# A change to a kernel

A Trainium2 kernel in raw Bass. Each change is traced through the code before it is run; then its result is given, and at the end why.

## The inputs

From the reference program:

~~~python
D_MODEL = 2048
BATCH = 1
SEQ = 256
DEPTH = 1
D_FF = 5632
CONV_WIDTH = 1024
CONV_K = 3
N_HEADS = 16
N_KV = 4
GROUP = N_HEADS // N_KV
HEAD_DIM = 64
ATTN_WIDTH = N_HEADS * HEAD_DIM
MIX_WIDTH = CONV_WIDTH + ATTN_WIDTH
KV_WIDTH = N_KV * HEAD_DIM
CMP_BLOCK = 32
CMP_STRIDE = 16
CMP_HIDDEN = 256
SLC_BLOCK = 64
SLC_TOPK = 16
N_LOCAL = 2
WINDOW = 512
Q_BLOCK = 128
N_GATES = 3
ROPE_THETA = 10000.0
EPS = 1e-6
NEG = -1e30
FORCE = 1e9
IN_WIDTH = 3 * CONV_WIDTH + ATTN_WIDTH + 6 * KV_WIDTH + N_GATES * N_HEADS
kernel_name = "hybrid_conv_nsa_macaron"
_drawn_inputs = setup_inputs
def setup_inputs(seed: int = 0) -> dict:
    key = jax.random.key(seed)
    ks = jax.random.split(key, 24)
    f32 = jnp.float32
    nrm = lambda k, shape, scale: (jax.random.normal(k, shape, f32) * scale)
    gain = lambda k, n: 1.0 + 0.02 * jax.random.normal(k, (DEPTH, n), f32)
    L = DEPTH
    return {
        "x": jax.random.normal(ks[0], (BATCH, SEQ, D_MODEL), f32),
        "ffn1_norm": gain(ks[1], D_MODEL),
        "ffn1_wg": nrm(ks[2], (L, D_MODEL, D_FF), D_MODEL ** -0.5),
        "ffn1_wu": nrm(ks[3], (L, D_MODEL, D_FF), D_MODEL ** -0.5),
        "ffn1_wd": nrm(ks[4], (L, D_FF, D_MODEL), D_FF ** -0.5),
        "mix_norm": gain(ks[5], D_MODEL),
        "w_in": nrm(ks[6], (L, D_MODEL, IN_WIDTH), D_MODEL ** -0.5),
        "conv_w": nrm(ks[7], (L, CONV_K, CONV_WIDTH), CONV_K ** -0.5),
        "cmp_k_w1": nrm(ks[8], (L, CMP_BLOCK, HEAD_DIM, CMP_HIDDEN), (CMP_BLOCK * HEAD_DIM) ** -0.5),
        "cmp_k_w2": nrm(ks[9], (L, CMP_HIDDEN, HEAD_DIM), CMP_HIDDEN ** -0.5),
        "cmp_k_pe": nrm(ks[10], (L, CMP_BLOCK, HEAD_DIM), 0.1),
        "cmp_v_w1": nrm(ks[11], (L, CMP_BLOCK, HEAD_DIM, CMP_HIDDEN), (CMP_BLOCK * HEAD_DIM) ** -0.5),
        "cmp_v_w2": nrm(ks[12], (L, CMP_HIDDEN, HEAD_DIM), CMP_HIDDEN ** -0.5),
        "cmp_v_pe": nrm(ks[13], (L, CMP_BLOCK, HEAD_DIM), 0.1),
        "conv_out_norm": gain(ks[14], CONV_WIDTH),
        "attn_out_norm": gain(ks[15], ATTN_WIDTH),
        "w_out": nrm(ks[16], (L, MIX_WIDTH, D_MODEL), MIX_WIDTH ** -0.5),
        "ffn2_norm": gain(ks[17], D_MODEL),
        "ffn2_wg": nrm(ks[18], (L, D_MODEL, D_FF), D_MODEL ** -0.5),
        "ffn2_wu": nrm(ks[19], (L, D_MODEL, D_FF), D_MODEL ** -0.5),
        "ffn2_wd": nrm(ks[20], (L, D_FF, D_MODEL), D_FF ** -0.5),
        "final_norm": 1.0 + 0.02 * jax.random.normal(ks[21], (D_MODEL,), f32),
    }
def setup_inputs(seed=0):
    import zlib
    import numpy as np
    out = dict(_drawn_inputs(seed))
    spreads = {}
    factors = {'ffn1_norm': 5.03,
     'cmp_k_pe': 5.458,
     'conv_out_norm': 5.827,
     'attn_out_norm': 5.85,
     'ffn2_norm': 8.0,
     'final_norm': 2.747}
    for name, (base, spread) in spreads.items():
        noise = np.random.default_rng([zlib.crc32(name.encode()), seed]).standard_normal(out[name].shape)
        drawn = base * np.exp(spread * noise) if base else spread * noise
        out[name] = __import__('jax').numpy.asarray(drawn.astype(out[name].dtype))
    for name, factor in factors.items():
        out[name] = (out[name] * factor).astype(out[name].dtype)
    return out
~~~

## The kernel

This version passes the check below. Parts that the changes do not touch are left out, as marked.

~~~python
import concourse.bass as bass
from concourse import mybir
from contextlib import ExitStack
F32 = mybir.dt.float32
F32R = mybir.dt.float32r
BF16 = mybir.dt.bfloat16
ALU = mybir.AluOpType
ACT = mybir.ActivationFunctionType
AX = mybir.AxisListType
P = 128
TOK = 256
NT = TOK // P
DM = 2048
FF = 5632
CH = 512
KD = DM // P
KF = FF // P
NFC = FF // CH
NDC = DM // CH
GK = 2
SLOTS = 4
CONV = 1024
CT = CONV // P
HEADS, KV, GRP, HD = 16, 4, 4, 64
CMP_BLOCK, CMP_STRIDE, CMP_HID = 32, 16, 256
NCMP = (TOK - CMP_BLOCK) // CMP_STRIDE + 1
NCP = 16
SQ = 32
QB = P // SQ
EPS = 1e-6
BIG = 1e30
JD = KD // GK
JF = KF // GK
JH = CT // GK
FFN_GROUPS = 2 * NFC * JD + NDC * JF
# ... lines 36 to 42 stand in the diff
CHUNK = [(GATE, 0), (GATE, 1), (GATE, 4), (GATE, 5), (GATE, 6), (PAIR, 2), (PAIR2, 2), (GATE, 7),
         (UP, 0), (UP, 1), (PAIR, 3), (PAIR2, 3), (UP, 4), (UP, 5), (UP, 6), (UP, 7)]
CHUNK3 = [(GATE, 0), (GATE, 4), (GATE, 5), (GATE, 6), (PAIR, 1), (PAIR2, 1), (GATE, 7), (UP, 0),
          (PAIR, 2), (PAIR2, 2), (UP, 4), (UP, 5), (PAIR, 3), (PAIR2, 3), (UP, 6), (UP, 7)]
THREE = (2, 4, 5, 6, 8, 10)
LATE = (0,) + THREE
H_QUAD = {1: 0, 2: 1, 3: 2}
PAIRS = 2
def chunk_table(n):
    return FIRST if n == 0 else CHUNK3 if n in THREE else CHUNK
def chunk_pairs(n):
    return [p for p, (kind, _) in enumerate(chunk_table(n)) if kind == PAIR]
LEFT, RIGHT = GATE, UP
HALF0 = [(LEFT, 0), (LEFT, 2), (LEFT, 4), (LEFT, 6), (LEFT, 8), (PAIR, 1), (PAIR2, 1), (LEFT, 9),
         (RIGHT, 0), (RIGHT, 2), (PAIR, 3), (PAIR2, 3), (RIGHT, 4), (RIGHT, 6), (PAIR, 5), (PAIR2, 5),
# ... lines 58 to 65 stand in the diff
HALF = [len(DOWN[part][0]) for part in range(2)]
def down_job(part):
    return [(h, p, kind, q) for h in range(NDC // 2) for p, (kind, q) in enumerate(DOWN[part][h])]
def chunk_slot(n):
    return CHUNK_SLOTS * n + (len(down_job(0)) if n >= PART0[1] else 0)
def down_slot(part, h=0):
    return chunk_slot(PART0[part] + PARTN[part] - 1) + CHUNK_SLOTS + h * HALF[part]
def left_end(part, h):
    return max(p for p, (kind, _) in enumerate(DOWN[part][h]) if kind in (LEFT, PAIR2)) + 1
def last_pair(part, h):
    return max(p for p, (kind, _) in enumerate(DOWN[part][h]) if kind == PAIR)
def left_steps(part):
    table = {}
    for h in range(NDC // 2):
        for k in range(5):
            at = h * HALF[part] + left_end(part, h) + 2 + k
            table.setdefault(min(at, 2 * HALF[1] - 1) if part else at, []).append((h, k))
    return table
def pairs():
    slots, jobs = [], []
    for part in range(2):
        for n in range(PART0[part], PART0[part] + PARTN[part]):
            slots += [chunk_slot(n) + p for p in chunk_pairs(n)]
            jobs.append(n)
        for h in range(NDC // 2):
            slots += [down_slot(part, h) + p for p, (kind, _) in enumerate(DOWN[part][h]) if kind == PAIR]
            jobs.append(("down", part, h))
    return slots, jobs
PAIR_SLOTS, PAIR_JOBS = pairs()
def pair_no(f, c):
    return f * len(PAIR_SLOTS) + PAIR_SLOTS.index(c - FFN0[f])
def job_no(f, key):
# ... lines 98 to 105 stand in the diff
MIX0 = FFN_GROUPS
N_IN = 11
# ... lines 108 to 115 stand in the diff
    order += k_slots[:1]
    for j in range(JD):
        order += [(("cmp",), j)] + k_slots[3 * j // 2 + 1:3 * (j + 1) // 2 + 1]
    order += k_slots[3 * JD // 2 + 1:]
    order += [(("in", jb), j) for jb in range(KW + 1, N_IN) for j in range(JD)]
    for half in range(2):
        order += [(("out", n), 2 * half + j) for n in ((1, 0) if half == 0 else (0, 1)) for j in range(JH // 2)]
    order += [(("out", n), j) for n in range(2, 2 * NDC) for j in range(JH)]
    return order
MIX_ORDER = mixer_order()
AT = {key: MIX0 + n for n, key in enumerate(MIX_ORDER)}
FFN0 = [0, MIX0 + len(MIX_ORDER)]
END = FFN0[1] + FFN_GROUPS
OUT0 = AT[("out", 1), 0]
# ... lines 130 to 160 left out
def mixer_banks():
# ... lines 162 to 168 left out
    for m in range(TICKS):
        if output_at(m) is not None:
            uses.append((("O", output_at(m)), 5))
        if fill_at(m) is not None:
# ... lines 173 to 184 left out
def count(c, i=None, per=0):
    return c if i is None else i * per + c
def build_program(nc, a, out):
# ... lines 188 to 226 left out
    raw = sb("raw", [P, SLOTS, GK, CH])
    w_hi = sb("w_hi", [P, SLOTS, GK, CH], F32R)
    w_lo = sb("w_lo", [P, SLOTS, GK, CH], F32R)
# ... lines 230 to 238 left out
    guT_hi = sb("guT_hi", [P, 4 * PARTN[0], TOK], F32R)
    guT_lo = sb("guT_lo", [P, 4 * PARTN[0], TOK], F32R)
# ... lines 241 to 243 left out
    gs_hi = sb("gs_hi", [P, QUADS[0], 4, P], F32R)
    gs_at = at[0]
    gs_lo = sb("gs_lo", [P, QUADS[0], 4, P], F32R)
# ... lines 247 to 257 left out
    gs = sb("gs", [P, QUADS[0], 4, P])
# ... lines 259 to 339 left out
    with ctx:
        ps = ctx.enter_context(nc.psum_tensor("ps", [P, 8, CH], F32))
        sem = lambda n: ctx.enter_context(nc.semaphore(n))
# ... lines 343 to 375 left out
        gu_hi = sem("gu_hi")
        gu_lo = sem("gu_lo")
        resid_done = sem("resid_done")
        t1_ready = sem("t1_ready")
        t2_ready = sem("t2_ready")
        t_ready = sem("t_ready")
        t_hi_ready = sem("t_hi_ready")
        hs_full = sem("hs_full")
        hs1_ready = sem("hs1_ready")
        hs2_ready = sem("hs2_ready")
        hs_ready = sem("hs_ready")
        hs_hi_ready = sem("hs_hi_ready")
        hs_lo_ready = sem("hs_lo_ready")
        gs1_ready = sem("gs1_ready")
# ... lines 390 to 395 stand in the diff
        prod1_copied = sem("prod1_copied")
        prod_free = sem("prod_free")
        prod_used = sem("prod_used")
        gate_added = sem("gate_added")
        left_read = sem("left_read")
        left_added = sem("left_added")
        right_read = sem("right_read")
        t_lo_ready = sem("t_lo_ready")
        pair_done = sem("pair_done")
        proj_done = sem("proj_done")
        q_roped = sem("q_roped")
        kvd_ready = sem("kvd_ready")
        ks_roped = sem("ks_roped")
        pads_zero = sem("pads_zero")
# ... lines 410 to 458 left out
        act_step = sem("act_step")
        dve_step = sem("dve_step")
        def landed_value(c, i=None, per=0):
            extra = sum(AT[("cmp",), j] <= c and AT[("cmp",), j] % SLOTS == c % SLOTS for j in range(JD))
# ... lines 463 to 467 left out
        def _(sp):
            def load(c, src, halves=None):
# ... lines 470 to 475 left out
                if halves is None:
# ... lines 477 to 487 left out
            def ffn(f):
                c0 = FFN0[f]
                for p, (kind, q) in enumerate(FIRST):
# ... lines 491 to 494 left out
                    else:
                        w = wg[f] if kind in (GATE, PAIR) else wu[f]
                        load(c0 + p, w[:, GK * q:GK * q + GK, 0:CH])
                for part in range(2):
                    first = max(PART0[part], 1)
                    chunks = PART0[part] + PARTN[part] - first
                    c = c0 + chunk_slot(first)
                    for n in range(first, first + chunks):
                        for p, (kind, q) in enumerate(chunk_table(n)):
                            w = wg[f] if kind in (GATE, PAIR) else wu[f]
                            load(c0 + chunk_slot(n) + p, w[:, GK * q:GK * q + GK, n * CH:n * CH + CH])
                    c = c0 + down_slot(part)
                    for g, (h, p, kind, q) in enumerate(down_job(part)):
                        n = 2 * h + (kind in (RIGHT, PAIR2))
                        if f == part == 1 and h == 0 and kind == RIGHT and q == 0:
                            sp.wait_ge(group_done, c)
                            sp.dma_start(g_fin[:, :], a["final_norm"].partition_broadcast(P)).then_inc(g_fin_landed, 16)
                        k = 4 * PART0[part] + GK * q
                        load(c + g, wd[f][:, k:k + GK, n * CH:n * CH + CH])
            ffn(0)
            for (job, j), c in AT.items():
                if c in PARK_AT:
                    n, t = divmod(PARK_AT.index(c), NT)
# ... lines 518 to 520 left out
                if c in BACK_AT:
                    n, t = divmod(BACK_AT.index(c), NT)
# ... lines 523 to 526 left out
                k = slice(GK * j, GK * j + GK)
# ... lines 528 to 531 left out
                else:
                    half, n = divmod(job[1], NDC)
                    k = GK * (JH + j if half else CONV_K_ORDER[j])
                    load(c, w_out[:, k:k + GK, n * CH:(n + 1) * CH])
# ... lines 536 to 543 left out
        def _(pool):
# ... lines 545 to 567 left out
            def gu_blocks(f, n, i=None):
                pool.wait_ge(gu_squares, count(NFC * f + n + 1, i, 1))
# ... lines 570 to 574 left out
            def ffn(f):
                with pool.Fori(0, NFC - 1) as i:
                    gu_blocks(f, 0, i)
                gu_blocks(f, NFC - 1)
# ... lines 579 to 608 left out
        def _(pe):
            mm = nc.tensor.matmul
            def group(c, i, per, hi, lo, k, banks, first, last, tiles=range(NT), signal=group_done, opened=(), skip=False):
                pe.wait_ge(lo_ready, count(c + 1, i, per))
                s = c % SLOTS
                for kk in range(GK):
                    for t, bank in enumerate(banks):
# ... lines 616 to 623 left out
                        ins = mm(o, x_lo, w_hi[:, s, kk, :], start=False, stop=last and kk == GK - 1,
                                 skip_group_check=skip)
                if signal is not None:
                    ins.then_inc(signal, 1)
            def seven_products(f, c, hi, lo, k, s_hi, s_lo, job, first, last, i=None, opens=None, hold=None):
                s = c % SLOTS
                x = lambda kk, t: (hi[:, k + kk, t * P:t * P + P], lo[:, k + kk, t * P:t * P + P])
                sm = lambda n: (s_hi[:, n - 1, :], s_lo[:, n - 1, :])
                w = lambda u, kk: (w_hi[:, s + u, kk, :], w_lo[:, s + u, kk, :])
                d = lambda n: (wt_hi[:, n, :], wt_lo[:, n, :])
                def product(bank, left, right, start=False, stop=False):
                    o, (x_hi, x_lo), (y_hi, y_lo) = ps[:, bank, :], left, right
                    mm(o, x_hi, y_hi, start=start, stop=False, skip_group_check=True)
                    mm(o, x_hi, y_lo, start=False, stop=False, skip_group_check=True)
                    return mm(o, x_lo, y_hi, start=False, stop=stop, skip_group_check=True)
                no = pair_no(f, c)
                pe.wait_ge(lo_ready, count(c + 1, i, CHUNK_SLOTS))
                if first and job:
                    pe.wait_ge(prod_free, count(job, i, 1))
                product(PROD1, x(0, 0), w(0, 0), first, last)
                product(0, x(1, 0), w(0, 1), stop=last).then_inc(group_done, 1)
                pe.wait_ge(t_lo_ready, count(2 * no + 1, i, 2 * PAIRS))
                product(PROD5, sm(1), d(T1), first, last)
                if hold is not None:
                    hold()
                product(PROD7, sm(3), d(T3), first, last)
                pe.wait_ge(lo_ready, count(c + 2, i, CHUNK_SLOTS))
                product(2, sm(4), w(1, 1), start=first if opens is None else opens).then_inc(group_done, 1)
                pe.wait_ge(t_lo_ready, count(2 * no + 2, i, 2 * PAIRS))
                product(PROD6, sm(2), d(T2), first, last)
                product(1, x(1, 1), d(T4), stop=last).then_inc(pair_done, 1)
            def compressed_group(c, j):
                pe.wait_ge(lo_ready, c + 1)
                s = c % SLOTS
                for kk in range(GK):
                    for v in range(2):
                        o = ps[:, 4 + v, 0:CMP_HID]
                        b = blk_st[:, GK * j + kk, v, :, :].rearrange("p s n -> p (s n)")
                        cols = slice(v * CMP_HID, (v + 1) * CMP_HID)
                        mm(o, b, w_hi[:, s, kk, cols], start=j == 0 and kk == 0, stop=False)
                        ins = mm(o, b, w_lo[:, s, kk, cols], start=False, stop=j == JD - 1 and kk == GK - 1)
                ins.then_inc(group_done, 1)
            def job(c, n, hi, lo, pair, i=None, per=0, after={}, before={}, ends=True, start=0):
                for j in range(start, n):
                    for f in before.get(j, ()):
                        f()
                    group(c + j, i, per, hi, lo, GK * j, [2 * pair, 2 * pair + 1], j == 0, ends and j == n - 1)
# ... lines 671 to 679 left out
            def x_transposes(which, n):
                if which == 0:
                    pe.wait_ge(x_landed[n], 16)
                else:
                    pe.wait_ge(resid_done, resid(R_FFN1B if which == 1 else R_ATT, n))
                    if which == 1 and n < 2:
                        pe.wait_ge(prod_free, job_no(0, ("down", 1, n)) + 1)
# ... lines 687 to 703 left out
            def first_group():
                for kk in range(GK):
# ... lines 706 to 727 left out
            def ffn(f):
# ... lines 729 to 737 left out
                for p, (kind, q) in enumerate(FIRST):
# ... lines 739 to 749 left out
                    if kind == PAIR:
                        first = p == chunk_pairs(0)[0]
                        seven_products(f, c + p, hT_hi, hT_lo, GK * q, hs_hi[:, H_QUAD[q], :, :],
                                       hs_lo[:, H_QUAD[q], :, :], job_no(f, 0), first, not first, opens=False,
                                       hold=(lambda: pe.wait_ge(vecs_ready, 2)) if f == 0 and first else None)
                    elif kind in (GATE, UP) and (f or p):
                        group(c + p, None, 0, hT_hi, hT_lo, GK * q, [2 * kind, 2 * kind + 1], q == 0,
# ... lines 757 to 763 left out
                def chunk(n, i=None):
                    c = FFN0[f] + chunk_slot(n)
                    if n == PART0[1]:
                        pe.wait_ge(left_read, 4 * (2 * f + 1))
                    else:
                        pe.wait_ge(silu_done, count(2 * (NFC * f + n), i, 2))
                    at_ = chunk_pairs(n)
                    for p, (kind, q) in enumerate(chunk_table(n)):
                        if n == THREE[0] and p == at_[0]:
                            pe.wait_ge(hs_lo_ready, 2 * f + 2)
                        if p == at_[0]:
                            if n == PART0[1]:
                                pe.wait_ge(right_read, NT * (2 * f + 2))
                            else:
                                pe.wait_ge(gu_done, count(2 * (NFC * f + n), i, 2))
                        if kind == PAIR:
                            h = H_QUAD[q]
                            seven_products(f, c + p, hT_hi, hT_lo, GK * q, hs_hi[:, h, :, :], hs_lo[:, h, :, :],
                                           job_no(f, n), p == at_[0], p == at_[-1], i)
                        elif kind in (GATE, UP):
                            group(c + p, i, CHUNK_SLOTS, hT_hi, hT_lo, GK * q, [2 * kind, 2 * kind + 1], q == 0,
                                  kind == UP and p == len(CHUNK) - 1, opened=(0,) if kind == UP else (), skip=True)
                def down(part):
                    c = FFN0[f] + down_slot(part)
                    chunks_done = NFC * f + PART0[part] + PARTN[part]
                    at_ = [[p for p, (kind, _) in enumerate(table) if kind == PAIR] for table in DOWN[part]]
                    order = down_job(part)
                    late = [g for g, (_, _, _, q) in enumerate(order) if q >= 2 * PARTN[part] - 2][0]
                    pe.wait_ge(silu_done, 2 * chunks_done)
                    pe.wait_ge(gu_lo, chunks_done - 1)
                    for g, (h, p, kind, q) in enumerate(order):
                        if g == late:
# ... lines 796 to 801 stand in the diff
                            elif h:
                                pe.wait_ge(resid_done, resid(R_FFN2B if f else R_FFN1B, 1))
                                if f == 0:
                                    for b in range(2):
                                        pe.wait_ge(free[4 + b], operand_use(1, b, 0) + 1)
                            else:
                                pe.wait_ge(gu_done, 2 * chunks_done)
# ... lines 809 to 816 stand in the diff
                                  kind == RIGHT and p == HALF[part] - 1, opened=(0,) if kind == RIGHT else (),
                                  skip=True)
                        if f == 0 and part == 1 and g in (X0_AT, len(order) - 1):
                            x_transposes(1, int(g > X0_AT))
                    if f == part == 1:
                        tail = [(c + g, job_[3]) for g, job_ in enumerate(order)][-SLOTS:]
                        for t in range(NT):
                            for c1, q in tail:
                                ends = c1 == END - 1
                                signal = group_done if t == NT - 1 else first_tile_done if ends else None
                                group(c1, None, 0, guT_hi, guT_lo, GK * q, [2, 3], False, ends, tiles=[t],
                                      signal=signal, skip=True)
                for n in range(1, PARTN[0]):
                    chunk(n)
                down(0)
                for n in range(PART0[1], NFC):
                    chunk(n)
                down(1)
# ... lines 835 to 923 left out
            def tick(m):
                if output_at(m) is not None:
                    weighted_values(output_at(m))
                if fill_at(m) is not None:
# ... lines 928 to 1002 left out
            def mixer():
# ... lines 1004 to 1032 left out
                for (job, j), c in AT.items():
                    n = job[-1]
                    if job[0] == "in":
# ... lines 1036 to 1044 left out
                        group(c, None, 0, hT_hi, hT_lo, GK * j, banks, j == 0, j == JD - 1)
# ... lines 1046 to 1051 left out
                    else:
# ... lines 1053 to 1064 left out
                        group(c, None, 0, hi, lo, GK * k, [2 * (n % 2), 2 * (n % 2) + 1], j == 0, j == JH - 1)
# ... lines 1066 to 1074 left out
        def _(act):
# ... lines 1076 to 1104 left out
            def scaled_operand(dst, tile0, vec0, banks):
                for b, (bank, n) in enumerate(banks):
# ... lines 1107 to 1112 left out
            def x_operand(which, n, b=None):
                vec0 = (V_FFN1, V_MIX, V_FFN2)[which]
                for b in range(2) if b is None else (b,):
# ... lines 1116 to 1137 left out
            def slot(f, c, kind, i=None):
                if kind == PAIR2:
                    hi_pair2(c, i)
                    wt_high(f, c - 1, 1, i)
                else:
                    hi(c, i, CHUNK_SLOTS)
                    if kind == PAIR:
                        wt_high(f, c, 0, i)
            def product1_copy(f, key, last, i=None):
                job = job_no(f, key)
# ... lines 1148 to 1155 left out
            def silu(f, n, i=None, tiles=range(NT)):
                if n == 0:
                    act.wait_ge(rs_done, (RS_FFN2 if f else RS_FFN1) + 1)
                else:
                    act.wait_ge(gu_squares, count(NFC * f + n, i, 1))
                for t in tiles:
                    act.wait_ge(gate_added, count(2 * (NFC * f + n) + t + 1, i, 2))
                    act.activation(gu[:, t, :], ps[:, t, :], ACT.Silu,
                                   scale=rs[:, RS_FFN2 if f else RS_FFN1, t:t + 1]).then_inc(silu_done, 1)
            def late_silu(f, n, t):
                if t == 0:
                    product1_copy(f, n, FFN0[f] + chunk_slot(n) + chunk_pairs(n)[-1])
                silu(f, n, tiles=(t,))
            def gu_operand(f, n, i=None):
                act.wait_ge(gu_moved, count(16 * QB * QB * (NFC * f + n + 1), i, 16 * QB * QB))
                part = int(n >= PART0[1])
                k = 4 * (n - PART0[part])
                dst = guT_hi[:, k:k + 4, :] if i is None else guT_hi[:, bass.ds(i * 4 + k, 4), :]
                act.activation(dst.rearrange("p k (g s) -> p k g s", s=SQ),
# ... lines 1175 to 1181 stand in the diff
                        "p q s t -> p (q s) t") for buf in (gs_hi, gs)]
                    act.activation(dst, src, ACT.Copy).then_inc(gs_hi_ready, 1)
            def ffn(f):
                c = FFN0[f]
                phase = RS_FFN2 if f else RS_FFN1
                if f == 0:
                    def x_ready(n):
                        act.wait_ge(x_landed[n], 16)
                        if n == 0:
                            act.wait_ge(x_half_landed, 16)
                            act.wait_ge(warm_done, 2)
                    sq = [lambda n=n: square(RS_FFN1, n, lambda: x_ready(n)) for n in range(NDC)]
                    op = [lambda n=n: x_operand(0, n) for n in range(NDC)]
# ... lines 1195 to 1201 left out
                for p, (kind, _) in enumerate(FIRST):
# ... lines 1203 to 1206 left out
                def chunk(n, i=None):
                    c = FFN0[f] + chunk_slot(n)
                    gu_at = 9 if n in THREE else 12
                    for p, (kind, _) in enumerate(chunk_table(n)):
                        slot(f, c + p, kind, i)
                        if n - 1 in LATE and n != PART0[1] and p < NT:
# ... lines 1213 to 1217 left out
                        if n != PART0[1]:
                            if p == gu_at:
                                gu_operand(f, n - 1, i)
                            if p == gu_at + 1:
                                gs_high(n - 1, quad_no(f, n - 1), i)
                        if n == PART0[1] and p == 0:
                            product1_copy(f, ("down", 0, 1), c - HALF[0] + last_pair(0, 1))
                        if p == 14 and n not in LATE:
                            product1_copy(f, n, c + chunk_pairs(n)[-1], i)
                        if p == 15 and n not in LATE:
                            silu(f, n, i, tiles=(0,))
                def down(part):
                    c = FFN0[f] + down_slot(part)
                    n_last = PART0[part] + PARTN[part] - 1
                    copies = {h * HALF[part] + left_end(part, h) + 2: h for h in range(NDC // 2)}
                    for g, (h, p, kind, _) in enumerate(down_job(part)):
                        slot(f, c + g, kind)
                        if n_last in LATE and g < NT:
# ... lines 1236 to 1246 stand in the diff
                                x_operand(1, 0)
                for n in range(1, PARTN[0]):
                    chunk(n)
                down(0)
                for n in range(PART0[1], NFC):
                    chunk(n)
                down(1)
            def projected(jb):
                act.wait_ge(group_done, done("in", jb))
                if jb == 0:
                    act.wait_ge(rs_done, RS_MIX + 1)
                if jb == CB_UP:
                    act.wait_ge(blk_lo_ready, 2)
                if jb == CC_LO:
                    act.wait_ge(u_ready, 2)
                for t in range(NT):
# ... lines 1263 to 1270 left out
                    else:
                        buf, half = {KC: (p_kvc, 0), CC_UP: (p_cc, 0), CH_UP: (p_h, 1), CB_UP: (p_b, 1),
                                     CC_LO: (p_cc, 0), CB_LO: (p_b, 0)}[jb]
                        dst = buf[:, t, half * CH:half * CH + CH]
# ... lines 1275 to 1418 left out
            def mixer():
# ... lines 1420 to 1431 left out
                for m in range(TICKS):
                    if output_at(m) is not None:
# ... lines 1434 to 1439 left out
                for n, c in enumerate((14, 15, 16, 18)):
# ... lines 1441 to 1445 left out
                for n, c in enumerate((30, 31, 36, 37)):
                    put(at(c), lambda n=n: q_operand(n))
                for n, c in enumerate((43, 44, 52, 53)):
# ... lines 1449 to 1451 left out
                for n, c in enumerate((46, 48, 55, 56)):
# ... lines 1453 to 1475 left out
                for m in range(TICKS):
                    if fill_at(m) is not None:
# ... lines 1478 to 1515 left out
        def _(dve):
# ... lines 1517 to 1523 left out
            def lo(c, i=None, per=0):
                dve.wait_ge(hi_ready, count(c + 1, i, per))
                s = c % SLOTS
                tt(w_lo[:, s, :, :], raw[:, s, :, :], w_hi[:, s, :, :].bitcast(F32),
                   ALU.subtract).then_inc(lo_ready, 1)
            def first_operands():
                for kk in range(2):
                    dve.wait_ge((first_hi, operand_hi)[kk], 1)
                    stt(out=hT_lo[:, kk, :], in0=ps[:, 2 + 2 * kk, kk * TOK:kk * TOK + TOK],
                        scalar=vecs[:, V_FFN1 + kk:V_FFN1 + kk + 1], in1=hT_hi[:, kk, :].bitcast(F32),
                        op0=ALU.mult, op1=ALU.subtract).then_inc((first_lo, free[4])[kk], 1)
                    dve.wait_ge((first_hi, hi_ready)[kk], 2 - kk)
                    tt(w_lo[:, 0, kk, :], raw[:, 0, kk, :], w_hi[:, 0, kk, :].bitcast(F32),
                       ALU.subtract).then_inc((first_lo, lo_ready)[kk], 1)
# ... lines 1538 to 1543 left out
            def scaled_operand(hi_t, lo_t, tile0, vec0, banks, op0):
                for b, bank in enumerate(banks):
                    dve.wait_ge(operand_hi, op0 + b + 1)
                    for kk in range(2):
                        k = tile0 + 2 * b + kk
                        ins = stt(out=lo_t[:, k, :], in0=ps[:, bank, kk * TOK:kk * TOK + TOK],
                                  scalar=vecs[:, vec0 + k:vec0 + k + 1], in1=hi_t[:, k, :].bitcast(F32),
                                  op0=ALU.mult, op1=ALU.subtract)
                    ins.then_inc(free[bank], 1)
            def x_operand(which, n, b=None):
                vec0 = (V_FFN1, V_MIX, V_FFN2)[which]
                for b in range(2) if b is None else (b,):
# ... lines 1556 to 1569 left out
            def weight_sums(f, c, i=None):
# ... lines 1571 to 1576 left out
                tt(wt[:, T1:T3 + 1, :], w[:, 2, :].unsqueeze(1).to_broadcast([P, 2, CH]), w[:, 0::3, :],
                   ALU.subtract).then_inc(t1_ready, 1)
                dve.wait_ge(t1_ready, count(no + 1, i, PAIRS))
                tt(wt[:, T2, :], w[:, 3, :], wt[:, T1, :], ALU.subtract).then_inc(t2_ready, 1)
                dve.wait_ge(t2_ready, count(no + 1, i, PAIRS))
                tt(wt[:, T4, :], w[:, 1, :], wt[:, T2, :], ALU.subtract).then_inc(t_ready, 1)
            def wt_low(f, c, half, i=None):
                dve.wait_ge(t_hi_ready, count(2 * pair_no(f, c) + half + 1, i, 2 * PAIRS))
                sl = slice(2 * half, 2 * half + 2)
                tt(wt_lo[:, sl, :], wt[:, sl, :], wt_hi[:, sl, :].bitcast(F32),
                   ALU.subtract).then_inc(t_lo_ready, 1)
            def slot(f, c, kind, i=None):
                if kind == PAIR2:
                    s = c % SLOTS
                    dve.wait_ge(hi_ready, count(c + 1, i, CHUNK_SLOTS))
                    tt(w_lo[:, s, 1, :], raw[:, s, 1, :], w_hi[:, s, 1, :].bitcast(F32),
                       ALU.subtract).then_inc(lo_ready, 1)
                    wt_low(f, c - 1, 1, i)
                else:
                    lo(c, i, CHUNK_SLOTS)
                    if kind == PAIR:
                        weight_sums(f, c, i)
                        wt_low(f, c, 0, i)
            def h_sums(f, late, step):
# ... lines 1601 to 1605 left out
                if step == 0:
                    for b in range(2):
                        dve.wait_ge(free[4 + b], operand_use(2 if f else 0, b, 1) + 1)
                    pick = lambda buf: buf[:, k0:k0 + 2 * quads, :].rearrange("p (q r) t -> p q r t", q=quads)
# ... lines 1610 to 1612 left out
                    tt(o(3), block_(1, 0), block_(0, 0), ALU.subtract)
                else:
                    dve.wait_ge(hs1_ready, no)
                    tt(o(2), o(1), block_(0, 0), ALU.subtract).then_inc(hs2_ready, 1)
                    dve.wait_ge(hs2_ready, no)
                    tt(o(4), block_(0, 1), o(2), ALU.subtract).then_inc(hs_ready, 1)
            def hs_low(f, late):
                sl = slice(0, 1) if late else slice(1, 3)
                dve.wait_ge(hs_hi_ready, 2 * f + late + 1)
                tt(hs_lo[:, sl, :, :], hs[:, sl, :, :], hs_hi[:, sl, :, :].bitcast(F32),
                   ALU.subtract).then_inc(hs_lo_ready, 1)
            def product_sums(f, key, i=None):
                no = count(job_no(f, key) + 1, i, 1)
# ... lines 1626 to 1629 left out
            def right_sums(f, key, i=None):
                no = count(job_no(f, key) + 1, i, 1)
# ... lines 1632 to 1634 left out
            def gate_products(f, n, i=None):
                dve.wait_ge(prod1_copied, count(job_no(f, n) + 1, i, 1))
# ... lines 1637 to 1639 left out
            def up_products(f, n, i=None):
                dve.wait_ge(group_done, count(FFN0[f] + chunk_slot(n) + CHUNK_SLOTS, i, CHUNK_SLOTS))
                dve.wait_ge(prod_free, count(job_no(f, n) + 1, i, 1))
                tt(ps[:, 2:4, :], ps[:, 2:4, :], z[:, :, :], ALU.add).then_inc(prod_used, 1)
                dve.wait_ge(prod_used, count(job_no(f, n) + 1, i, 1))
            def left_residual(f, part, h, step):
                key = ("down", part, h)
                job = job_no(f, key)
# ... lines 1648 to 1677 left out
                    dve.wait_ge(prod_used, job + 1)
                    if part == 1:
                        dve.sem_inc(resid_done, NT)
            def right_residual(f, h):
                dve.wait_ge(group_done, FFN0[f] + down_slot(0, h) + HALF[0])
                cols = slice((2 * h + 1) * CH, (2 * h + 2) * CH)
                for t in range(NT):
                    stt(out=x[:, t, cols], in0=ps[:, 2 + t, :], scalar=0.5, in1=x[:, t, cols], op0=ALU.mult,
                        op1=ALU.add).then_inc(right_read, 1)
                dve.wait_ge(right_read, NT * (2 * f + h + 1))
            def up(f, n, i=None):
                dve.wait_ge(silu_done, count(2 * (NFC * f + n + 1), i, 2))
                for t in range(NT):
# ... lines 1691 to 1697 stand in the diff
                if quad is not None:
                    dve.wait_ge(gu_moved, count(16 * QB * QB * (NFC * f + n + 1), i, 16 * QB * QB))
                    _, buf, _ = gs_parts(n, i)
                    o = lambda m: buf[:, m - 1, :].rearrange("p (a s) -> p a s", s=SQ)
                    src = lambda t, kk: gu_raw[:, t, :, (2 + kk) * SQ:(3 + kk) * SQ]
                    tt(o(1), src(1, 0), src(1, 1), ALU.add).then_inc(gs1_ready, 1)
                    tt(o(3), src(1, 0), src(0, 0), ALU.subtract)
                    dve.wait_ge(gs1_ready, count(quad + 1, i, 1))
                    tt(o(2), o(1), src(0, 0), ALU.subtract).then_inc(gs2_ready, 1)
                    dve.wait_ge(gs2_ready, count(quad + 1, i, 1))
                    tt(o(4), src(0, 1), o(2), ALU.subtract).then_inc(gs_ready, 1)
            def gu_operand(f, n, quad, i=None):
                dve.wait_ge(gu_hi, count(NFC * f + n + 1, i, 1))
                k = 4 * (n - PART0[int(n >= PART0[1])])
                sl = slice(k, k + 4) if i is None else bass.ds(i * 4 + k, 4)
                split = lambda u: u.rearrange("p k (g s) -> p k g s", s=SQ)
                ins = tt(split(guT_lo[:, sl, :]), gu_raw[:, :, :, :].rearrange("p t a (k s) -> p k (t a) s", s=SQ),
                         split(guT_hi[:, sl, :].bitcast(F32)), ALU.subtract)
                if quad is None:
                    ins.then_inc(gu_lo, 1)
            def gs_low(n, quad, i=None):
# ... lines 1719 to 1725 stand in the diff
                    ins = nc.vector.transpose(gu_sq[:, t, :].rearrange("p (c k s) -> p c k s", c=QB, s=SQ),
                                              gu[:, t, :].rearrange("p (k c s) -> p c k s", c=QB, s=SQ))
                ins.then_inc(gu_squares, 1)
            def residual(n, done, pair, scale):
                dve.wait_ge(group_done, done)
                for t in range(NT):
                    xs = x[:, t, n * CH:n * CH + CH]
                    stt(out=xs, in0=ps[:, 2 * pair + t, :], scalar=scale(t), in1=xs,
                        op0=ALU.mult, op1=ALU.add).then_inc(resid_done, 1)
            half = lambda t: 0.5
            def final_gains(n):
                dve.wait_ge(g_fin_landed, 16)
                dve.wait_ge(resid_done, resid(R_FFN2B, n))
                for t in range(NT):
                    cols = slice(n * CH, n * CH + CH)
                    tt(y_fin[:, t, cols], x[:, t, cols], g_fin[:, cols], ALU.mult).then_inc(xg_ready, 1)
            def ffn(f):
# ... lines 1743 to 1755 left out
                for p, (kind, _) in enumerate(FIRST):
# ... lines 1757 to 1761 left out
                def chunk(n, i=None):
                    c = FFN0[f] + chunk_slot(n)
                    gu_at = 9 if n in THREE else 12
                    for p, (kind, _) in enumerate(chunk_table(n)):
                        slot(f, c + p, kind, i)
                        if n == PART0[1]:
                            if p in TURN_STEPS:
                                left_residual(f, 0, 1, TURN_STEPS.index(p))
                            if p == 3:
                                right_residual(f, 1)
                        else:
# ... lines 1773 to 1785 left out
                            if p == gu_at:
                                gu_sums(f, n - 1, quad_no(f, n - 1), i)
                            if p == gu_at + 1:
                                gu_operand(f, n - 1, quad_no(f, n - 1), i)
                            if p == (14 if n in THREE else gu_at + 1):
                                gs_low(n - 1, quad_no(f, n - 1), i)
# ... lines 1792 to 1795 left out
                def down(part):
                    c = FFN0[f] + down_slot(part)
                    n_last = PART0[part] + PARTN[part] - 1
                    order = down_job(part)
                    steps_at = left_steps(part)
                    for g, (h, p, kind, _) in enumerate(order):
                        slot(f, c + g, kind)
                        if n_last in LATE and g == 0:
                            gate_products(f, n_last)
                        if n_last in LATE and g == 1:
                            right_sums(f, n_last)
                        if g == 2:
                            up_products(f, n_last)
                            up(f, n_last)
                        if g == 3:
# ... lines 1811 to 1828 stand in the diff
                for n in range(PART0[1], NFC):
                    chunk(n)
                down(1)
            def rope(x_lo, x_hi, x_all, s_lo, s_hi, s_all, cos, sin, shape_half, shape_all, last_out=None,
                     last_in=None):
                seq(tt(s_lo, x_hi, sin[0].to_broadcast(shape_half), ALU.mult))
                seq(tt(s_hi, x_lo, sin[1].to_broadcast(shape_half), ALU.mult))
                seq(tt(x_all, x_all, cos.to_broadcast(shape_all), ALU.mult))
                if last_out is None:
                    return tt(x_all, x_all, s_all, ALU.add)
                return tt(last_out, last_in(x_all), last_in(s_all), ALU.add)
            def rope_q(half, t, part):
                dve.wait_ge(proj_done, projections(Q0 + half))
# ... lines 1842 to 1881 left out
            def q_low(n):
                dve.wait_ge(q_hi_ready, n + 1)
                for par in range(2):
                    rows_, other = slice(par * HD, par * HD + HD), slice(HD - par * HD, P - par * HD)
                    ins = tt(q_st[other, 2 * n:2 * n + 2, par, :], qT[rows_, 2 * n:2 * n + 2, :],
                             q_st[rows_, 2 * n:2 * n + 2, par, :].bitcast(F32), ALU.subtract)
                ins.then_inc(q_lo_ready, 1)
            def k_low(br, par):
# ... lines 1890 to 1893 left out
                for dst in (par, 1 - par):
                    ins = tt(k_lo[dst * HD:dst * HD + HD, par::2, br, :], src,
                             k_hi[rows_, par::2, br, :].bitcast(F32), ALU.subtract)
                if par:
                    ins.then_inc(free[bank], 1)
            def v_low(t):
                dve.wait_ge(v_hi_ready, t + 1)
                tt(v_st[:, t, :, :, 1, :], p_kv[:, t, :, :, 1, :], v_st[:, t, :, :, 0, :].bitcast(F32),
                   ALU.subtract).then_inc(v_lo_ready, 1)
# ... lines 1903 to 1914 left out
            def gate_weights():
                dve.wait_ge(gate_w_hi, 1)
                tt(wg_st[:, :, 1, :], w_gate[:, :, :], wg_st[:, :, 0, :].bitcast(F32), ALU.subtract).then_inc(gate_w_lo, 1)
            def blocks_lo(h):
                dve.wait_ge(blk_hi_ready, h + 1)
                k = slice(8 * h, 8 * h + 8)
                tt(blk_st[:, k, :, 1, :], blk_f[:, k, :].rearrange("p k (v n) -> p k v n", v=2),
                   blk_st[:, k, :, 0, :].bitcast(F32), ALU.subtract).then_inc(blk_lo_ready, 1)
# ... lines 1923 to 1947 left out
            def prob_low(u, f):
                bank, use = USE["PT", u, f]
                dve.wait_ge(pT_hi_ready, use - USE["PT", 0, 0][1] + 1)
                tt(pT_lo[:, f, :], ps[:, bank, :], pT_hi[:, f, :].bitcast(F32), ALU.subtract).then_inc(free[bank], 1)
# ... lines 1952 to 2001 left out
            def conv_operand(n):
                for q, c in enumerate((2 * n, 2 * n + 1)):
                    dve.wait_ge(ycT_hi_ready, {2: 0, 3: 2, 0: 4, 1: 6}[n] + q + 1)
                    stt(out=ycT_lo[:, c, :], in0=cv(c), scalar=vecs[:, V_GC + c:V_GC + c + 1],
                        in1=ycT_hi[:, c, :].bitcast(F32), op0=ALU.mult, op1=ALU.subtract).then_inc(ycT_lo_ready, 1)
# ... lines 2007 to 2057 left out
            def compressed_min():
# ... lines 2059 to 2064 left out
                low = lows.rearrange("p (q r two) -> p two q r", r=GRP, two=2)
                dst = pc[:, :, :, :].rearrange("p t (jp two r) n -> p two (t jp) r n", two=2, r=GRP)
                for par in range(2):
                    tt(dst[:, par, :, :, :], s[:, par, :, :, :], low[:, par, :, :].unsqueeze(3).to_broadcast(
                        [P, 4, GRP, NCP]), ALU.subtract).then_inc(cdiff_ready, 1)
# ... lines 2070 to 2083 left out
            def att_operand(n):
                for q, c in enumerate((2 * n, 2 * n + 1)):
                    dve.wait_ge(aT_hi_ready, 2 * n + q + 1)
                    stt(out=aT_lo[:, c, :], in0=yT[:, c, :], scalar=vecs[:, V_GA + c:V_GA + c + 1],
                        in1=aT_hi[:, c, :].bitcast(F32), op0=ALU.mult, op1=ALU.subtract).then_inc(aT_lo_ready, 1)
            conv_scale = lambda t: rs[:, RS_CONV, t:t + 1]
            att_scale = lambda t: rs[:, RS_ATT, t:t + 1]
            def mixer():
# ... lines 2092 to 2108 left out
                for n, c in enumerate((16, 17, 20, 21)):
                    put(at(c), lambda n=n: blocks(*divmod(n, 2)))
                for n, c in enumerate((18, 19, 22, 25, 26, 28, 30, 32)):
# ... lines 2112 to 2116 left out
                for n, c in enumerate((44, 45, 54, 55)):
                    put(at(c), lambda n=n: q_low(n))
                for n, c in enumerate((42, 43, 51, 52)):
                    put(at(c), lambda n=n: rope_ks(*divmod(n, 2)))
                put(at(46), gelu_cube)
                for n, c in enumerate((47, 49, 56, 58)):
# ... lines 2123 to 2151 left out
                for m in range(TICKS):
                    if fill_at(m) is not None:
# ... lines 2154 to 2235 left out
~~~

## The check

Each version is built for the chip and then run in the instruction-level simulator with its race detector on. The run must end, and the outputs must be finite and agree with the reference within bounds. A version can fail by a data race, a semaphore race, a deadlock, NaN or inf, wrong values, a read of memory that it has not written, or a refusal by the build. The simulator fills memory that was never written with NaN and refuses most reads of bytes that still belong to an earlier tile.

## Change 1, to the kernel above

~~~diff
--- before.py
+++ after.py
@@ -36,7 +36,7 @@
 PART0 = [0, 6]
 PARTN = [6, 5]
 CHUNK_SLOTS = 2 * JD
-QUADS = [4, 3]
+QUADS = [4, 4]
 GATE, UP, PAIR, PAIR2 = range(4)
 FIRST = [(GATE, 0), (GATE, 1), (UP, 0), (UP, 1), (GATE, 4), (GATE, 5), (UP, 4), (UP, 5),
          (PAIR, 2), (PAIR2, 2), (GATE, 6), (GATE, 7), (PAIR, 3), (PAIR2, 3), (UP, 6), (UP, 7)]
@@ -58,8 +58,8 @@
          (RIGHT, 8), (LEFT, 10), (LEFT, 11), (RIGHT, 9), (PAIR, 7), (PAIR2, 7), (RIGHT, 10), (RIGHT, 11)]
 DOWN = [[HALF0, HALF0],
         [[(LEFT, 0), (LEFT, 2), (LEFT, 4), (LEFT, 6), (LEFT, 7), (PAIR, 1), (PAIR2, 1), (RIGHT, 0),
-          (RIGHT, 2), (RIGHT, 4), (PAIR, 3), (PAIR2, 3), (LEFT, 8), (LEFT, 9), (PAIR, 5), (PAIR2, 5),
-          (RIGHT, 6), (RIGHT, 7), (RIGHT, 8), (RIGHT, 9)],
+          (RIGHT, 2), (RIGHT, 4), (PAIR, 3), (PAIR2, 3), (LEFT, 8), (RIGHT, 6), (PAIR, 5), (PAIR2, 5),
+          (PAIR, 9), (PAIR2, 9), (RIGHT, 7), (RIGHT, 8)],
          [(LEFT, 0), (LEFT, 2), (LEFT, 4), (LEFT, 5), (LEFT, 6), (LEFT, 7), (LEFT, 8), (LEFT, 9),
           (PAIR, 1), (PAIR2, 1), (RIGHT, 0), (RIGHT, 2), (PAIR, 3), (PAIR2, 3)]
          + [(RIGHT, q) for q in (4, 5, 6, 7, 8, 9)]]]
@@ -98,8 +98,14 @@
     return f * len(PAIR_JOBS) + PAIR_JOBS.index(key)
 def quad_no(f, n):
     part = int(n >= PART0[1])
+    q = quad_place(n)
+    return None if q is None else f * sum(QUADS) + part * QUADS[0] + q
+def quad_place(n):
+    part = int(n >= PART0[1])
+    if n == NFC - 1:
+        return QUADS[1] - 1
     q = n - PART0[part]
-    return f * sum(QUADS) + part * QUADS[0] + q if q < QUADS[part] else None
+    return q if q < QUADS[part] - part else None
 R_FFN1B, R_CONV, R_ATT, R_FFN2B = range(4)
 def resid(stage, n):
     return NT * (stage * NDC + n + 1)
@@ -108,8 +114,9 @@
 IN_COL = [4096, 3072, 3584, 4608, 5120, 2560, 512, 2048, 0, 1536, 1024]
 KC, Q0, Q1, KS, KW, CC_UP, CH_UP, CC_LO, CH_LO, CB_UP, CB_LO = range(N_IN)
 GU_AT = 3
-X0_AT = 22
+X0_AT = 23
 TURN_STEPS = [0, 1, 2, 3, 14]
+LAST_SUMS = 11
 def mixer_order():
     order = [(("in", jb), j) for jb in range(KS) for j in range(JD)]
     k_slots = [(("in", jb), j) for jb in (KS, KW) for j in range(JD)]
@@ -390,6 +397,7 @@
         gs2_ready = sem("gs2_ready")
         gs_ready = sem("gs_ready")
         gs_hi_ready = sem("gs_hi_ready")
+        last_gs_lo = sem("last_gs_lo")
         prod_d = sem("prod_d")
         prod_e = sem("prod_e")
         prod_f = sem("prod_f")
@@ -796,6 +804,8 @@
                             pe.wait_ge(gu_lo, chunks_done)
                         if p == 0 and h:
                             pe.wait_ge(left_read, 2 * (2 * (2 * f + part) + h))
+                        if kind == PAIR and part and q == 2 * PARTN[1] - 1:
+                            pe.wait_ge(last_gs_lo, f + 1)
                         if p == at_[h][0]:
                             if h and part == 0:
                                 pe.wait_ge(right_read, NT * (2 * f + 1))
@@ -809,8 +819,9 @@
                         if f == part == h == 1 and p >= HALF[part] - SLOTS:
                             continue
                         if kind == PAIR:
-                            seven_products(f, c + g, guT_hi, guT_lo, GK * q, gs_hi[:, q // 2, :, :],
-                                           gs_lo[:, q // 2, :, :], job_no(f, ("down", part, h)), p == at_[h][0],
+                            place = quad_place(PART0[part] + q // 2)
+                            seven_products(f, c + g, guT_hi, guT_lo, GK * q, gs_hi[:, place, :, :],
+                                           gs_lo[:, place, :, :], job_no(f, ("down", part, h)), p == at_[h][0],
                                            p == at_[h][-1])
                         elif kind in (LEFT, RIGHT):
                             group(c + g, None, 0, guT_hi, guT_lo, GK * q, [2 * kind, 2 * kind + 1], q == 0,
@@ -1175,7 +1186,7 @@
                                gu_raw[:, :, :, :].rearrange("p t a (k s) -> p k (t a) s", s=SQ),
                                ACT.Copy).then_inc(gu_hi, 1)
             def gs_high(n, quad, i=None):
-                q = n - PART0[int(n >= PART0[1])]
+                q = quad_place(n)
                 if quad is not None:
                     act.wait_ge(gs_ready, count(quad + 1, i, 1))
                     dst, src = [buf[:, q, :, :] if i is None else buf[:, bass.ds(i + q, 1), :, :].rearrange(
@@ -1236,11 +1247,13 @@
                             late_silu(f, n_last, g)
                         if g == (12 if part == 0 else 10):
                             gu_operand(f, n_last)
+                        if part and g == LAST_SUMS + 1:
+                            gs_high(n_last, quad_no(f, n_last))
                         if g in copies:
                             h1 = copies[g]
                             product1_copy(f, ("down", part, h1), c + h1 * HALF[part] + last_pair(part, h1))
                         if part == 1:
-                            for n, g1 in enumerate((23, 25, 39)):
+                            for n, g1 in enumerate((25, 27, 39)):
                                 if g == g1 and (f or n < 2):
                                     x_square(RS_FINAL if f else RS_MIX, n, resid(R_FFN2B if f else R_FFN1B, n))
                             if f == 0 and g == X0_AT + 4:
@@ -1691,7 +1704,7 @@
                     stt(out=gu[:, t, :], in0=ps[:, 2 + t, :], scalar=rs[:, RS_FFN2 if f else RS_FFN1, t:t + 1],
                         in1=gu[:, t, :], op0=ALU.mult, op1=ALU.mult).then_inc(gu_done, 1)
             def gs_parts(n, i):
-                q = n - PART0[int(n >= PART0[1])]
+                q = quad_place(n)
                 return [b[:, q, :, :] if i is None else b[:, bass.ds(i + q, 1), :, :].rearrange(
                     "p q s t -> p (q s) t") for b in (gs_lo, gs, gs_hi)]
             def gu_sums(f, n, quad, i=None):
@@ -1719,7 +1732,8 @@
                 if quad is not None:
                     dve.wait_ge(gs_hi_ready, count(quad + 1, i, 1))
                     low, buf, high = gs_parts(n, i)
-                    tt(low, buf, high.bitcast(F32), ALU.subtract).then_inc(gu_lo, 1)
+                    tt(low, buf, high.bitcast(F32), ALU.subtract).then_inc(
+                        last_gs_lo if n == NFC - 1 else gu_lo, 1)
             def gu_transpose(f, n, i=None):
                 dve.wait_ge(gu_done, count(2 * (NFC * f + n + 1), i, 2))
                 for t in range(NT):
@@ -1811,18 +1825,22 @@
                             gu_transpose(f, n_last)
                         if g == (12 if part == 0 else 10):
                             gu_operand(f, n_last, None)
+                        if part and g == LAST_SUMS:
+                            gu_sums(f, n_last, quad_no(f, n_last))
+                        if part and g == LAST_SUMS + 2:
+                            gs_low(n_last, quad_no(f, n_last))
                         if g in steps_at:
                             for step in steps_at[g]:
                                 left_residual(f, part, *step)
                         if part == 0 and g == HALF[0] + 4:
                             right_residual(f, 0)
                         if part == 1:
-                            if g == HALF[1] + 2:
+                            if g == HALF[1] + 4:
                                 residual(1, FFN0[f] + down_slot(1, 1), 1, half)
                             if f == 0 and g == X0_AT + 4:
                                 x_operand(1, 0)
-                            if f == 1 and g in (23, 25, 39):
-                                final_gains((23, 25, 39).index(g))
+                            if f == 1 and g in (25, 27, 39):
+                                final_gains((25, 27, 39).index(g))
                 for n in range(1, PARTN[0]):
                     chunk(n)
                 down(0)
~~~

### Trace

1. Hunks in order.
 - `QUADS = [4, 4]`: quad numbering, eight per FFN instead of seven.
 - `DOWN[1][0]`: LEFT 9 and RIGHT 9 become pair 9, and the order of RIGHT 6 and the last entries changes.
 - `quad_no`/`quad_place`: chunk 10 gets place 3.
 - `X0_AT` 22 to 23; new `LAST_SUMS = 11`; new semaphore `last_gs_lo`.
 - PE: wait on `last_gs_lo` before pair q=9; gs index through `quad_place`.
 - ACT: `gs_high` index; a call at g=12; squares at 25 and 27.
 - DVE: `gs_parts` index; `gs_low` increments `last_gs_lo` for n=10; `gu_sums` at g=11 and `gs_low` at g=13; residual at HALF[1]+4; gains at 25 and 27.

2. Table. The new h=0 row holds 5 LEFT, 2, 3 RIGHT, 2, L8, R6, 2, 2, R7, R8: 20 entries, so `HALF[1]` stays 20 (the h=1 row also has 20) and every slot constant built on it holds. Left q: 0,2,4,6,7,8 plus pairs 1,3,5,9, all ten. Right q: 0,2,4,6,7,8 plus the same pairs, all ten. Each weight block is used once per column half.

3. Slot of the new pair. `seven_products` uses `w(1, kk)` at slot s+1, so s must not be 3. Pairs at p=5, 10, 14 and HALF0's p=20 in passing code rule out bases 2, 1 and 3, so the base is 0 mod 4. p=16 gives s=0 and s+1=1. In bounds.

4. Quad numbers. Part 0: n=0..3 give places 0..3; n=4,5 give None. Part 1: n=6,7,8 give 0,1,2; n=9 has q=3, not < 4-1, so None; n=10 gives 3. `quad_no`: 0..3, 4..6, 7 for f=0 and 8..15 for f=1. Each of `gs1_ready`, `gs2_ready`, `gs_ready`, `gs_hi_ready` gets one increment per quad in that order, so n=10 of f=0 waits for 8 after seven earlier ones. No gap. Pair q=9 uses `quad_place(6 + 4)` = 3, and the sums take tiles `2+kk` of chunk 10, which are guT tiles 18 and 19 of the part: `GK * 9`. They match.

5. Does `gu_lo` still count one per chunk? In `down`, `gu_operand(f, n_last, None)` increments `gu_lo`; `gs_low` for n=10 goes to `last_gs_lo`. Chunks with a quad increment in `gs_low`, n=9 in `gu_operand`. Total 11 per FFN; `late` is the first q >= 8, still L8 at g=12, waiting `chunks_done`. `last_gs_lo` has one producer, and PE waits f+1. One increment per f meets it.

6. Producer chain for place 3 in part 1. DVE g=10 writes guT_lo; g=11 waits `gu_moved` and writes `gs[:,3]`, ending with `gs_ready`; ACT g=12 waits `gs_ready`, writes `gs_hi[:,3]`; DVE g=13 waits `gs_hi_ready`, writes `gs_lo[:,3]`; PE at g=16 waits `last_gs_lo`. Both the high and low parts precede the read, since the low part waits for the high. No cycle: DVE's g=13 needs at most PE's slot of g=9, long released when PE waits at 16.

7. Are old readers of place 3 finished? PE read it in down(0) at pair q=7, p=20 of both halves, the last time at g=44. By down(1) the weight slots have been recycled many times behind PE's `group_done`, and ACT/DVE operate on later slots. The old reads are over. `gs_at = at[0]` suggests a buffer laid over the gs memory; that placement is in omitted lines. PE still reads places 0 and 1 at g=28 and 32, later than place 3 at g=16, so a tenant waiting for the region as a whole waits long enough; nothing printed puts one in place 3 alone.

8. `gu_raw`: `gu_sums` reads it after the `gu_lo` increment of g=10. Could the next Pool write overtake it? `gu_blocks` waits `gu_squares` for the next chunk, incremented by a later DVE transpose, behind `gu_sums` on that queue; the Trainium skill's PSUM page calls VectorE's queue strict FIFO, and `gs1_ready`/`gs2_ready`/`gs_hi_ready` waits have also made DVE observe those sums finish. Closed.

9. Pairs at 14 and 16 are now only two slots apart; the closest before was four (8 and 12). Is wt overwritten early? For wt itself, DVE at g=15 runs `wt_low(..., 1)`, which waits `t_hi_ready`, so ACT has read all of wt before `weight_sums` at g=16. For `wt_hi` and `wt_lo`, PE reads T2 and T4 last, signalled by `pair_done`. The wait in `wt_high` is omitted. With a spacing of four, a slot wait on the group four back covers only the first product of the old pair, before T1 and T3 are read, so the passing code needs another ordering; `pair_done` exists per pair and `pair_no` is spacing-free. PE's pair 14 needs only slots 14, 15 and their t_lo, so an ACT or DVE wait for it at 16 ends.

10. Left end: PAIR2 9 at p=17 gives `left_end` 18, steps at g=20..24, copy at g=20. PE at g=20 waits `left_read` 6 (f=0). While blocked it has finished 19, which lets DVE reach g=23. Is the read by step 3? Part 0 has `left_end` 22 and steps from 24 = HALF[0], the identical alignment, with the same helper, and TURN_STEPS delays step 4 to p=14 while PE waits for `left_read` at p=0. So the read comes in steps 0..3.

11. Step 4 at g=24 increments `resid_done` by NT, then `residual(1)` at the same g. PE runs through g=23, then `x_transposes(1, 0)` waits for that value 2 and `prod_free`. DVE's g=24 needs slot 20 back, which PE has finished. A transpose after 20 or earlier would have been the danger; 23 is not. ACT squares at 25 and 27 and DVE gains at 25 and 27 follow g=24.

12. h=1 pair at g=28 waits `resid_done` (4 for f=0) and, for f=0, `free[4+b]` from `x_operand` at g=27; DVE's slot 27 needs PE's 23. Banks 2,3 are read by `residual(1)` at g=24 and next written at g=28 behind that wait. Banks 0,1 reopen at g=20 behind `left_read`. Stops: `at_[0][-1]` is 16, and L8 at 12 is before it; the last RIGHT is p=19.

13. Forecast: the riskiest new access is the overwrite of `wt_hi`/`wt_lo` by the adjacent pair; a per-pair wait that spacing four already demands is what closes it, though that line is omitted. All printed counts agree, so a pass is expected, with the residual risk a race there or in an overlay.

Verdict before the run: it passes the check (chance of passing: 77 in 100).

### Result

The version passed the check. It also gave the right result on a Trainium2 chip.

## Why change 1 passed

A near version failed with a data race:

~~~text
RaceCondition: Single-core race (core 0)
READ(x_61) without proper synchronization with prior op WRITE(x_61) which is DVE instruction #684, but this READ is only synchronized with DVE instructions through #682.
Prior Instruction I-15667 : DVE TensorScalarPtr wait:S[prod_e]>=14 out=[dt.float32@x_61_set+2048:[[4096, 128], [1, 512]]] in=[dt.float32@z_83_set+512:[[1024, 128], [1, 512]], 0.5, dt.float32@x_61_set+2048:[[4096, 128], [1, 512]]] op0=AluOpType.mult reverse0=False op1=AluOpType.add reverse1=False apply_transpose=False is_tensor_scalar_addr=False is_scalar_tensor_tensor=True is_tensor_tensor_scan=False negate_second_output=False  update:S[left_added]++1
[cut]
~~~

From that version to this one (the hunks that bear on the fault; one other is left out):

~~~diff
--- before.py
+++ after.py
@@ -115,5 +115,5 @@
 KC, Q0, Q1, KS, KW, CC_UP, CH_UP, CC_LO, CH_LO, CB_UP, CB_LO = range(N_IN)
 GU_AT = 3
-X0_AT = 22
+X0_AT = 23
 TURN_STEPS = [0, 1, 2, 3, 14]
 LAST_SUMS = 11
@@ -1254,8 +1254,8 @@
                             product1_copy(f, ("down", part, h1), c + h1 * HALF[part] + last_pair(part, h1))
                         if part == 1:
-                            for n, g1 in enumerate((23, 25, 39)):
+                            for n, g1 in enumerate((25, 27, 39)):
                                 if g == g1 and (f or n < 2):
                                     x_square(RS_FINAL if f else RS_MIX, n, resid(R_FFN2B if f else R_FFN1B, n))
-                            if f == 0 and g == X0_AT + 3:
+                            if f == 0 and g == X0_AT + 4:
                                 x_operand(1, 0)
                 for n in range(1, PARTN[0]):
@@ -1836,10 +1836,10 @@
                             right_residual(f, 0)
                         if part == 1:
-                            if g == HALF[1] + 2:
+                            if g == HALF[1] + 4:
                                 residual(1, FFN0[f] + down_slot(1, 1), 1, half)
-                            if f == 0 and g == X0_AT + 3:
+                            if f == 0 and g == X0_AT + 4:
                                 x_operand(1, 0)
-                            if f == 1 and g in (23, 25, 39):
-                                final_gains((23, 25, 39).index(g))
+                            if f == 1 and g in (25, 27, 39):
+                                final_gains((25, 27, 39).index(g))
                 for n in range(1, PARTN[0]):
                     chunk(n)
~~~

The easiest break is `resid_done`, which counts two producers. `left_residual` ends with `dve.sem_inc(resid_done, NT)` after writing x for `n=0`; `residual(1, ...)` adds two more for `n=1`. The ACT `x_square` for `n=0` tests only the total, `resid(R_FFN1B, 0)` = 2; `x_transposes(1, 0)` waits for that total and for `prod_free` too. The total means `n=0` only if the left write is counted first.

The new row ends its left part at 18, so `left_steps` puts steps 0 to 4 at g=20 to 24. The line `if g == HALF[1] + 4:` runs the residual at g=24, after the `steps_at` loop in the same trip.

The near version kept `HALF[1] + 2`, g=22. Its two increments made the total 2 before step 4 at g=24, so a reader could pass early. The message fits: the unsynchronized write covers token tile 1, columns 0 to 511 of x, updates `left_added`, and waits `prod_e` >= 14, which is job 13, `("down", 1, 0)` at f=0. The reader is not named; likely it is the ACT square for `n=0`. The rule, from the code and the message: where the increments of a shared count come in a fixed order, as here on DVE, a wait on the count does not order a reader after a write whose increment comes later than those it counts. A chip run of the near version: not run.

The trace in hindsight. The forecast was right. Step 11 decided it: "Step 4 at g=24 increments `resid_done` by NT, then `residual(1)` at the same g", though it did not say that the reverse order would let the value 2 be met by the wrong producer. Step 11 is false in "A transpose after 20 or earlier would have been the danger": by its own rule, slot 24 needs only slot 20 back, so the limit is 19. Step 5's "n=9 in `gu_operand`" omits n=4, which also has no quad; n=5 is the `n_last` of part 0 and falls under its sentence on `down`, and the total of 11 holds. Step 9's "covers only the first product of the old pair" undercounts: `seven_products` issues two products, into `PROD1` and bank 0, before its first `group_done`, though both still precede the reads of T1 and T3.

Step 13 names `wt_hi`/`wt_lo` as the riskiest access, while the near run failed on x. Steps 7 and 9 rest on left-out lines, the overlay and the wait in `wt_high`; in this run the pass settles both doubts for the simulator only.

To carry over. When a table change delays one producer of a semaphore that two producers count on, recheck that the other producer's increments still come later, since a waiter on the total cannot tell them apart.
